# A change to a kernel

A Trainium2 kernel in Tile for eight cores. Each change is traced through the code before it is run; then its result is given, and at the end why.

## The inputs

From the reference program:

~~~python
D_MODEL = 2048
BATCH = 1
SEQ = 256
DEPTH = 1
D_MIX = D_MODEL
D_FOX = D_MIX // 2
D_HGRN = D_MIX - D_FOX
FOX_HEADS = 8
FOX_HEAD_DIM = D_FOX // FOX_HEADS
HGRN_EXPAND = 128
HGRN_HEADS = D_HGRN // HGRN_EXPAND
HGRN_DV = D_HGRN // HGRN_HEADS
D_FF = 5632
CONV_WIDTH = 3
PLE_DIM = 256
Q_BLOCK = 128
CHUNK = 64
EPS = 1e-6
OFF_FOX_K = D_FOX
OFF_FOX_V = 2 * D_FOX
OFF_FOX_F = 3 * D_FOX
OFF_HG_Q = OFF_FOX_F + FOX_HEADS
OFF_HG_F = OFF_HG_Q + D_HGRN
OFF_HG_I = OFF_HG_F + D_HGRN
OFF_HG_G = OFF_HG_I + D_HGRN
N_IN = OFF_HG_G + D_HGRN
kernel_name = 'fox_hgrn2_parallel_hybrid_block'
_drawn_inputs = setup_float32
def setup_float32(seed: int = 0) -> dict:
    key = jax.random.key(0)
    ks = jax.random.split(key, 20)
    f32 = jnp.float32
    def nrm(k, shape, fan_in):
        return jax.random.normal(k, shape, f32) * fan_in ** -0.5
    def gain(k, shape):
        return 1.0 + 0.01 * jax.random.normal(k, shape, f32)
    return {
        'x': jax.random.normal(ks[0], (BATCH, SEQ, D_MODEL), f32),
        'p': jax.random.normal(ks[1], (DEPTH, BATCH, SEQ, PLE_DIM), f32),
        'g_mix_pre': gain(ks[2], (DEPTH, D_MODEL)),
        'w_in': nrm(ks[3], (DEPTH, D_MODEL, N_IN), D_MODEL),
        'b_fox_f': jax.random.uniform(ks[4], (DEPTH, FOX_HEADS), f32, minval=1.0, maxval=4.0),
        'w_hgrn_lb': 0.1 * jax.random.normal(ks[5], (DEPTH, D_HGRN), f32),
        'g_hgrn_out': gain(ks[6], (DEPTH, HGRN_DV)),
        'w_out': nrm(ks[7], (DEPTH, D_MIX, D_MODEL), D_MIX),
        'g_mix_post': gain(ks[8], (DEPTH, D_MODEL)),
        'g_ffn_pre': gain(ks[9], (DEPTH, D_MODEL)),
        'w_up': nrm(ks[10], (DEPTH, D_MODEL, 2 * D_FF), D_MODEL),
        'conv_w': nrm(ks[11], (DEPTH, CONV_WIDTH, 2 * D_FF), CONV_WIDTH),
        'conv_b': 0.01 * jax.random.normal(ks[12], (DEPTH, 2 * D_FF), f32),
        'w_down': nrm(ks[13], (DEPTH, D_FF, D_MODEL), D_FF),
        'g_ffn_post': gain(ks[14], (DEPTH, D_MODEL)),
        'g_ple_in': gain(ks[15], (DEPTH, D_MODEL)),
        'w_ple_gate': nrm(ks[16], (DEPTH, D_MODEL, D_MODEL), D_MODEL),
        'w_ple_proj': nrm(ks[17], (DEPTH, PLE_DIM, D_MODEL), PLE_DIM),
        'g_ple_post': gain(ks[18], (DEPTH, D_MODEL)),
    }
def setup_float32(seed=0):
    import zlib
    import numpy as np
    out = dict(_drawn_inputs(seed))
    spreads = {}
    factors = {'g_mix_pre': 3.495,
     'g_hgrn_out': 34.377,
     'g_mix_post': 35.768,
     'g_ffn_pre': 40.4,
     'conv_b': 41.867,
     'g_ffn_post': 184.293,
     'g_ple_in': 175.018,
     'g_ple_post': 200.0}
    for name, (base, spread) in spreads.items():
        noise = np.random.default_rng([zlib.crc32(name.encode()), seed]).standard_normal(out[name].shape)
        drawn = base * np.exp(spread * noise) if base else spread * noise
        out[name] = __import__('jax').numpy.asarray(drawn.astype(out[name].dtype))
    for name, factor in factors.items():
        out[name] = (out[name] * factor).astype(out[name].dtype)
    return out
def setup_inputs():
    return {k: jnp.asarray(v).astype(jnp.bfloat16) for k, v in setup_float32(0).items()}
~~~

## The kernel

This version passes the check below.

~~~python
import numpy as np
import concourse.bass as bass
from concourse import mybir
from concourse.libnrt import PhysicalAddress, get_dma_mask_from_physical, logical_to_physical_core_id
ACTF = mybir.ActivationFunctionType
ALU = mybir.AluOpType
AX = mybir.AxisListType
BF = mybir.dt.bfloat16
HF = mybir.dt.float16
F32 = mybir.dt.float32
EPS = 1e-6
D = 2048
G8 = [list(range(8))]
HS = (64, 32, 16, 8, 4, 2, 1)
def input_shard_spec():
    a = ("core_a", "core_b", "hbm")
    return {
        "x": (None, None, "hbm"),
        "w_in": (None, "hbm", None),
        "g_mix_pre": (None, "hbm"),
        "w_out": (None, None, a),
        "w_down": (None, a, None),
        "w_ple_gate": (None, None, a),
        "w_ple_proj": (None, None, a),
        "g_mix_post": (None, a),
        "g_ffn_pre": (None, a),
        "g_ffn_post": (None, a),
        "g_ple_in": (None, a),
        "g_ple_post": (None, a),
    }
def _constants():
    t = np.arange(128)
    s = t[:, None]
    cols = [s > t]
    for h in HS:
        mid = t - t % (2 * h) + h - 1
        lower = (t % (2 * h)) < h
        cols.append(np.where(lower, (s > t) & (s <= mid), (s > mid) & (s <= t)))
    cols.append(s <= t)
    s32, t32 = np.arange(128)[:, None] % 32, np.arange(32)[None, :]
    for h in HS[2:]:
        same = (s32 // (2 * h)) == (t32 // (2 * h))
        cols.append(same & (s32 % (2 * h) < h) & (t32 % (2 * h) >= h))
    cols.append(s32 == t32)
    cols.append(np.where(s < t, -1e30, 0.0))
    return np.concatenate(cols, axis=1).astype(mybir.dt.np(BF))
def kernel(tc, ins, outs):
    nc = tc.nc
    pid = nc.sync.partition_id()
    E = mybir.EngineType
    with (
        tc.sbuf_pool(name="sb", bufs=1) as sb,
        tc.sbuf_pool(name="wk", bufs=2) as wk,
        tc.psum_pool(name="ps", bufs=1) as pp,
        tc.manual_schedule(engines={E.PE, E.Activation, E.DVE, E.Pool, E.SP}),
    ):
        _body(tc, nc, ins, outs, pid, sb, wk, pp)
def _body(tc, nc, ins, outs, pid, sb, wk, pp):
    act, vec, pool, pe, sp = nc.scalar, nc.vector, nc.gpsimd, nc.tensor, nc.sync
    share = {"fs00": "Yh0", "fs01": "Yf0", "fs10": "Yh1", "fs11": "Yf1", "fr00": "w_k", "fr01": "w_hg",
             "fr10": "w_v", "fr11": "x", "HP00": "w_hf", "HP01": "w_if", "HP10": "w_hq", "HP11": "w_q", "OT0": "EK", "OT1": "EQ", "HG": "EB",  "w_mx": "hT",
             "w_g": "w_o", "aT0": "prod", "uc0": "cst", "cb0": "snd0", "cb1": "snd1", "cb2": "snd2",
             "mg_m0": "r_hf", "mg_m1": "r_hq", "h_m0": "gg", "h_m1": "ge", "mg_f0": "r_k", "mg_f1": "r_hg",
             "h_f0": "r_v", "h_f1": "r_if", "t_z0": "gs", "t_z1": "ro", "u_z0": "r_q", "u_z1": "rB", "z0": "zt", "z1": "ab",
             "r2B0": "qT", "r2B1": "kT", "xs": "diag", "hs0": "lf", "hs1": "kk", "di": "ja0", "t_q": "t_hq", "t_k": "t_hq", "t_hg": "t_hq"}
    def S(name, shape, dt=BF):
        return sb.tile(shape, dt, name=name, tag=share.get(name, name))
    def W(name, shape, dt=BF):
        return wk.tile(shape, dt, name=name)
    def P(bank, name, shape, dt=F32):
        return pp.tile(shape, dt, name=name, tag=f"b{bank}")
    def mm(out, lhsT, rhs, start, stop):
        return pe.matmul(out, lhsT, rhs, start=start, stop=stop, skip_group_check=True)
    def after(inst, other):
        tc.add_manual_dep(inst.ins, other.ins.name,
                          mybir.DependencyInfo(mybir.DependencyClass.Sync, mybir.DependencyReason.DATA),
                          reason="placed by hand")
    epst = S("epst", [128, 1], F32)
    vec.memset(epst[:], EPS)
    def rsqrt(out, ssum, n):
        act.activation(out, ssum, ACTF.Ln, scale=1.0 / n, bias=epst[:])
        act.activation(out, out, ACTF.Exp, scale=-0.5)
    pair = pid // 2
    x = S("x", [128, 2, 1024])
    xsrc = ins["x"][0].rearrange("(a p) f -> p a f", p=128)
    for a in range(2):
        act.dma_start(out=x[:, a, :], in_=xsrc[:, a, :])
    act.preload_act_table_set("natural_log_exp_and_others")
    gv = S("gv", [13, 128])
    sp.dma_start(out=gv[0:8, :], in_=ins["g_mix_pre"][0].rearrange("(k f) -> k f", f=128))
    const = nc.inline_tensor(_constants(), name="mix_consts")
    cst = S("cst", list(const.shape))
    c_seg = cst[:, 0:1024]
    c_pre = cst[:, 1024:1152]
    c_msk = cst[:, 1152:1344]
    c_cau = cst[:, 1344:1472]
    win = ins["w_in"][0].rearrange("(kt p) n -> p kt n", p=128)
    def load_in(name, off, gate=None, n=256):
        t = S(name, [128, 8, n])
        d = sp.dma_start(out=t[:, :, 0:256], in_=win[:, :, bass.ds(pair * 256 + off, 256)])
        if gate is not None:
            after(d, gate)
        return t
    w_hf = load_in("w_hf", 4104)
    w_hq = load_in("w_hq", 3080)
    mine = {e: e.partition_id() % 2 for e in (act, vec)}
    other = {e: (e.partition_id() + 1) % 2 for e in (act, vec)}
    ident = S("ident", [128, 128])
    pool.memset(ident[:], 1.0)
    pool.affine_select(ident[:], ident[:], pattern=[[1, 128]], base=0, channel_multiplier=-1,
                       compare_op=ALU.is_equal, fill=0.0)
    identf = S("identf", [128, 128], F32)
    pool.tensor_copy(identf[:], ident[:])
    identh = S("identh", [128, 128], HF)
    pool.tensor_copy(identh[:], ident[:])
    onec = S("onec", [128, 256])
    pool.memset(onec[:], 1.0)
    c_one = onec[:, 0:128]
    onef = S("onef", [128, 128], F32)
    pool.memset(onef[:], 1.0)
    def warm(bank, n):
        pw = P(bank, "pwarm", [128, 256])
        for _ in range(n):
            mm(pw[:], c_one, onec[:], True, True)
    AT = S("AT", [128, 2, 128], HF)
    pool.memset(AT[:], 0.0)
    Yh = [S(f"Yh{b}", [128, 8, 128], HF) for b in range(2)]
    Yf = [S(f"Yf{b}", [128, 8, 128], HF) for b in range(2)]
    STm = [S(f"STm{b}", [128, 8, 3], F32) for b in range(2)]
    H = [[S(f"H{b}{m}", [128, 8, 128], HF) for m in range(2)] for b in range(2)]
    fs = [[S(f"fs{b}{p}", [128, 8, 128]) for p in range(2)] for b in range(2)]
    def gather(cc, sem, dst, src):
        send(cc, sem, dst, src)()
    def send(cc, sem, dst, src):
        inc = cc.remote_dma_broadcast_einops(dst, src, remote_sem=sem, repeat="R p f -> S p R f")
        return lambda: cc.wait_inc(sem, inc, acquire=[dst])
    names = ("ss", "hf", "hq", "if", "q", "k", "hg", "v")
    xc = S("xc", [128, 2, 2, 256])
    width = {"ss": 2, "if": 258}
    recv = {n: S("r_" + n, [128, width.get(n, 256)], F32) for n in names}
    flat = [t[:] for t in Yh + Yf] + [STm[0][:], STm[1][:], H[0][0][:], H[1][0][:]] + [recv[n][:] for n in names] + [xc[:, 1], H[0][1][:], H[1][1][:]]
    with tc.collective(replica_groups=G8, shared_outs=flat, sems=len(flat)) as cc:
        def sendbuf(n):
            w = width.get(n, 256)
            return sb.tile([128, w], F32, name="s_" + n, tag=f"snd{names.index(n) % 3}")
        def swap(n, src):
            sem = cc.sems[8 + names.index(n)]
            for arm in tc.SwitchCoreId([mybir.EngineType.Pool], n=128):
                dst = logical_to_physical_core_id(arm.logical ^ 1, arm.node_id_4, trn_type="TRN2")
                pa = PhysicalAddress.from_phys(dst)
                cc.remote_dma(recv[n][:], src[:], remote_sem=sem, pid=pa.pnc, routing_id=pa.rid,
                              dma_engine_mask=get_dma_mask_from_physical(arm.pa.phys, dst))
            cc.wait_inc(sem, 16, acquire=[recv[n][:]])
        def swap_x(sem):
            for arm in tc.SwitchCoreId([mybir.EngineType.Pool], n=128):
                rank = arm.logical % 8
                dst = logical_to_physical_core_id(arm.logical ^ 1, arm.node_id_4, trn_type="TRN2")
                pa = PhysicalAddress.from_phys(dst)
                c = 256 * ((rank ^ 1) % 4)
                for h in range(2):
                    cc.remote_dma(xc[:, 1, h], x[:, h, c : c + 256], remote_sem=sem, pid=pa.pnc, routing_id=pa.rid,
                                  dma_engine_mask=get_dma_mask_from_physical(arm.pa.phys, dst))
            cc.wait_inc(sem, 32, acquire=[xc[:, 1]])
        ss = S("ss", [128, 2, 2], F32)
        s0 = S("s0", [128, 2], F32)
        rx = S("rx", [128, 2], F32)
        warm(5, 9)
        pg = P(6, "pg", [128, 8], BF)
        pe.transpose(pg[:], gv[0:8, :], ident[0:8, 0:8])
        gT = S("gT", [128, 8], F32)
        hT_ = S("hT", [128, 8, 256], HF)
        hT = [hT_[:, k, :] for k in range(8)]
        ptx = [P(g, f"ptx{g}", [128, 4, 128], BF) for g in range(4)]
        def evac(g):
            a, k0 = g // 2, 4 * (g % 2)
            o = hT_[:, k0 : k0 + 4, 128 * a : 128 * a + 128]
            if g != 1:
                vec.tensor_tensor(o, ptx[g][:], gT[:, k0 : k0 + 4].unsqueeze(2).to_broadcast([128, 4, 128]), ALU.mult)
            else:
                for k in range(4):
                    act.activation(o[:, k, :], ptx[g][:, k, :], ACTF.Copy, scale=gT[:, k0 + k : k0 + k + 1])
        for a in range(2):
            for kt in range(8):
                pe.transpose(ptx[2 * a + kt // 4][:, kt % 4, :], x[:, a, 128 * kt : 128 * kt + 128], ident[:])
        def square(a):
            ja = S(f"ja{a}", [128, 512])
            jv = S(f"jv{a}", [128, 512])
            act.activation(ja[:], x[:, a, 0:512], ACTF.Square, accum_out=ss[:, a, 0:1])
            return vec.scalar_tensor_tensor(jv[:], x[:, a, 512:1024], 1.0, x[:, a, 512:1024], ALU.mult, ALU.mult,
                                            accum_out=ss[:, a, 1:2])
        sq = square(0)
        vec.tensor_copy(gT[:], pg[:])
        evac(0)
        evac(1)
        evac(2)
        evac(3)
        square(1)
        sso = sendbuf("ss")
        vec.tensor_tensor(sso[:], ss[:, :, 0], ss[:, :, 1], ALU.add)
        swap("ss", sso)
        w_if = load_in("w_if", 5128, sq, 258)
        def tokmajor(bank, name, w, hook=None):
            ps = P(bank, name, [128, 2, 256])
            for b in range(2):
                if b and hook:
                    hook()
                for kt in range(8):
                    m = mm(ps[:, b, :], hT[kt][:, 128 * b : 128 * b + 128], w[:, kt, 0:256], b == 0 and kt == 0, kt == 7)
            return ps, m
        def featmajor(bank, name, w):
            ps = P(bank, name, [128, 2, 256])
            for h in range(2):
                for kt in range(8):
                    m = mm(ps[:, h, :], w[:, kt, 128 * h : 128 * h + 128], hT[kt], h == 0 and kt == 0, kt == 7)
            return ps, m
        def tok(ps, e, which, b=None):
            c = bass.ds(which[e] * 128, 128)
            return ps[:, :, c] if b is None else ps[:, b, c]
        def send_feat(n, ps):
            o = sendbuf(n)
            act.copy(o[:].unsqueeze(1), ps[:, bass.ds(other[act], 1), :])
            swap(n, o)
        def sum_feat(n, ps):
            t = S(f"t_{n}", [128, 256], F32)
            vec.tensor_tensor(t[:].unsqueeze(1), ps[:, bass.ds(mine[vec], 1), :], recv[n][:].unsqueeze(1), ALU.add)
            return t
        pz, m_hf = tokmajor(4, "pz_hf", w_hf)
        d = sp.dma_start(out=w_if[:, :, 256:258], in_=win[:, :, bass.ds(pair * 2 + 3072, 2)])
        after(d, m_hf)
        for i, n in enumerate(("g_ffn_pre", "g_ple_in")):
            d = sp.dma_start(out=gv[8 + 2 * i : 10 + 2 * i, :], in_=ins[n][0].rearrange("(k f) -> k f", f=128))
            after(d, m_hf)
        d = sp.dma_start(out=gv[12:13, :], in_=ins["g_hgrn_out"][0:1, :])
        after(d, m_hf)
        bfox = S("bfox", [128, 1])
        d = sp.dma_start(out=bfox[:], in_=ins["b_fox_f"][0:1, bass.ds(pid, 1)].to_broadcast([128, 1]))
        after(d, m_hf)
        d = sp.dma_start(out=cst[:], in_=const[:, :])
        after(d, m_hf)
        w_q = load_in("w_q", 0, m_hf)
        s_hf = sendbuf("hf")
        act.copy(s_hf[:].rearrange("p (b c) -> p b c", b=2), tok(pz, act, other))
        swap("hf", s_hf)
        vec.tensor_tensor(s0[:], sso[:], recv["ss"][:], ALU.add)
        rsqrt(rx[:], s0[:], D)
        diag = S("diag", [128, 2, 128], F32)
        for a in range(2):
            vec.tensor_scalar(diag[:, a, :], ident[:], rx[:, a : a + 1], None, ALU.mult)
        ps_hq, m_hq = featmajor(7, "ps_hq", w_hq)
        send_feat("hq", ps_hq)
        prB = P(6, "prB", [128, 2, 128])
        for a in range(2):
            m_rb = mm(prB[:, a, :], onef[:], diag[:, a, :], True, True)
        w_hg = load_in("w_hg", 6152, m_rb)
        rB = S("rB", [128, 256], F32)
        zt = S("zt", [128, 2, 128], F32)
        ab = S("ab", [128, 2, 128], F32)
        zm = S("zm", [128, 2, 128], F32)
        lf = S("lf", [128, 2, 128], HF)
        kk = S("kk", [128, 2, 128], HF)
        vec.tensor_tensor(zt[:], tok(pz, vec, mine), recv["hf"][:].rearrange("p (b c) -> p b c", b=2), ALU.add)
        for b in range(2):
            vec.tensor_scalar(zt[:, b], zt[:, b], rx[:, b : b + 1], None, ALU.mult)
        act.activation(ab[:], zt[:], ACTF.Abs)
        act.activation(ab[:], ab[:], ACTF.Exp, scale=-1.0)
        act.activation(ab[:], ab[:], ACTF.Ln, bias=1.0)
        vec.tensor_scalar(zm[:], zt[:], 0.0, -1.0, ALU.max, ALU.mult)
        vec.tensor_copy(rB[:], prB[:].rearrange("p a t -> p (a t)"))
        pz_if, _ = tokmajor(5, "pz_if", w_if)
        pf = P(0, "pf", [128, 2, 2])
        for b in range(2):
            for kt in range(8):
                m_if = mm(pf[:, b, :], hT[kt][:, 128 * b : 128 * b + 128], w_if[:, kt, 256:258], b == 0 and kt == 0, kt == 7)
        w_k = load_in("w_k", 1024, m_if)
        s_if = sendbuf("if")
        vec.scalar_tensor_tensor(lf[:], zt[:], 0.0, ab[:], ALU.min, ALU.subtract)
        vec.tensor_tensor(zm[:], zm[:], ab[:], ALU.subtract)
        zf = S("zf", [128, 2, 1], F32)
        vec.tensor_copy(s_if[:, 256:258].unsqueeze(2), pf[:, :, bass.ds(other[vec], 1)])
        vec.tensor_copy(zf[:], pf[:, :, bass.ds(mine[vec], 1)])
        act.activation(kk[:], zm[:], ACTF.Exp)
        qT = S("qT", [128, 2, 128], HF)
        t_hq = sum_feat("hq", ps_hq)
        vec.tensor_tensor(qT[:].rearrange("p b t -> p (b t)"), t_hq[:], rB[:], ALU.mult)
        s_i = s_if[:, 0:256].rearrange("p (b c) -> p b c", b=2)
        for b in range(2):
            act.activation(s_i[:, b], tok(pz_if, act, other, b), ACTF.Copy, scale=rx[:, b : b + 1])
        swap("if", s_if)
        EB = S("EB", [128, 2, 8, 128], HF)
        for b in range(2):
            for c in range(2):
                pD = P(2 * b + c, f"pD{b}{c}", [128, 512])
                if b == 1 and c == 0:
                    mm(pD[:, 0:128], lf[:, b, :], c_pre, True, True)
                    mm(pD[:, 128:512], lf[:, b, :], c_seg[:, 128:512], True, True)
                else:
                    mm(pD[:], lf[:, b, :], c_seg[:, 512 * c : 512 * c + 512], True, True)
                act.activation(EB[:, b, 4 * c : 4 * c + 4, :].rearrange("p l t -> p (l t)"), pD[:], ACTF.Exp)
        pkT = P(4, "pkT", [128, 2, 128], HF)
        for b in range(2):
            pe.transpose(pkT[:, b, :], kk[:, b, :], identh[:])
        kT = S("kT", [128, 2, 128], HF)
        vec.tensor_copy(kT[:], pkT[:])
        ps_q, m_q = featmajor(6, "ps_q", w_q)
        w_v = load_in("w_v", 2048, m_q)
        send_feat("q", ps_q)
        EK = S("EK", [128, 2, 8, 128], HF)
        EQ = S("EQ", [128, 2, 8, 128], HF)
        def products(e, b, c, which=(0, 1)):
            for dst, src, skip in [((EK, kT, 1), (EQ, qT, 0))[i] for i in which]:
                l0 = 1 if c == 0 and b == skip else 4 * c
                l1 = 4 * c + 4
                e.tensor_tensor(dst[:, b, l0:l1, :], EB[:, b, l0:l1, :],
                                src[:, b, :].unsqueeze(1).to_broadcast([128, l1 - l0, 128]), ALU.mult)
        ps_hg, m_hg = featmajor(4, "ps_hg", w_hg)
        send_feat("hg", ps_hg)
        products(vec, 0, 0)
        products(vec, 0, 1)
        fa = S("fa", [128, 2], F32)
        lff = S("lff", [128, 2], HF)
        zf_ = zf[:, :, 0]
        bfx = S("bfx", [128, 1], F32)
        vec.tensor_copy(bfx[:], bfox[:])
        vec.tensor_tensor(zf_, zf_, recv["if"][:, 256:258], ALU.add)
        for b in range(2):
            vec.tensor_scalar(zf[:, b, :], zf[:, b, :], rx[:, b : b + 1], bfx[:], ALU.mult, ALU.add)
        act.activation(fa[:], zf_, ACTF.Abs)
        act.activation(fa[:], fa[:], ACTF.Exp, scale=-1.0)
        act.activation(fa[:], fa[:], ACTF.Ln, bias=1.0)
        products(vec, 1, 0)
        products(vec, 1, 1)
        ps_k, m_k = featmajor(7, "ps_k", w_k)
        w_o = S("w_o", [128, 16, 256])
        osrc = ins["w_out"][0].rearrange("(kt p) n -> p kt n", p=128)
        d = sp.dma_start(out=xc[:, 0], in_=xsrc[:, :, bass.ds((pid % 4) * 256, 256)])
        after(d, m_hg)
        def load_o(gate, q):
            d = sp.dma_start(out=w_o[:, 8 * q : 8 * q + 8, :], in_=osrc[:, 8 * q : 8 * q + 8, :])
            after(d, gate)
        load_o(m_hg, 0)
        load_o(m_k, 1)
        send_feat("k", ps_k)
        t_q = sum_feat("q", ps_q)
        fq = S("fq", [128, 256], HF)
        vec.scalar_tensor_tensor(fq[:], t_q[:], float(128 ** -0.5), rB[:], ALU.mult, ALU.mult)
        vec.tensor_scalar(zf_, zf_, 0.0, -1.0, ALU.min, ALU.mult)
        vec.tensor_tensor(lff[:], zf_, fa[:], ALU.add)
        iv = S("iv", [128, 2, 128], HF)
        r_i = recv["if"][:, 0:256].rearrange("p (b c) -> p b c", b=2)
        for b in range(2):
            vec.scalar_tensor_tensor(iv[:, b], tok(pz_if, vec, mine, b), rx[:, b : b + 1], r_i[:, b], ALU.mult, ALU.add)
        t_hg = sum_feat("hg", ps_hg)
        gg = S("gg", [128, 256], F32)
        ge = S("ge", [128, 256], F32)
        vec.tensor_tensor(gg[:], t_hg[:], rB[:], ALU.mult)
        fk = S("fk", [128, 256], HF)
        pAd = P(1, "pAd", [128, 2, 6, 32])
        for b in range(2):
            for g in range(4):
                sl = slice(32 * g, 32 * g + 32)
                mm(pAd[sl, b, 5, :], kT[:, b, sl], qT[:, b, sl], True, True)
                for l in range(5):
                    mm(pAd[sl, b, l, :], EK[:, b, 3 + l, sl], EQ[:, b, 3 + l, sl], True, True)
        pA = P(0, "pA", [128, 3, 128])
        for b in range(2):
            mm(pA[0:64, 1 + b, 64:128], EK[:, b, 1, 0:64], EQ[:, b, 1, 64:128], True, True)
            mm(pA[0:32, 1 + b, 32:64], EK[:, b, 2, 0:32], EQ[:, b, 2, 32:64], True, True)
            mm(pA[64:96, 1 + b, 96:128], EK[:, b, 2, 64:96], EQ[:, b, 2, 96:128], True, True)
        m_sc = mm(pA[:, 0, :], EK[:, 0, 0, :], EQ[:, 1, 0, :], True, True)
        prod = S("prod", [128, 2, 192], F32)
        red = S("red", [128, 2, 32], F32)
        vec.tensor_tensor(prod[:], pAd[:].rearrange("p b l t -> p b (l t)"),
                          c_msk.unsqueeze(1).to_broadcast([128, 2, 192]), ALU.mult)
        t_k = sum_feat("k", ps_k)
        vec.tensor_tensor(fk[:], t_k[:], rB[:], ALU.mult)
        vec.tensor_reduce(red[:], prod[:].rearrange("p b (l t) -> p b t l", l=6), AX.X, ALU.add)
        A01 = S("A01", [128, 128], HF)
        act.copy(AT[0:64, :, 64:128], pA[0:64, 1:3, 64:128])
        act.copy(AT[0:32, :, 32:64], pA[0:32, 1:3, 32:64])
        act.copy(AT[64:96, :, 96:128], pA[64:96, 1:3, 96:128])
        act.copy(A01[:], pA[:, 0, :])
        act.activation(ge[:], gg[:], ACTF.Abs)
        act.activation(ge[:], ge[:], ACTF.Exp, scale=-1.0)
        act.activation(ge[:], ge[:], ACTF.Ln, bias=1.0)
        pS = P(3, "pS", [128, 384])
        bc = lambda b: lff[:, b : b + 1].to_broadcast([128, 128])
        mm(pS[:, 0:128], bc(0), c_pre, True, False)
        mm(pS[:, 128:256], bc(0), c_pre, False, False)
        mm(pS[:, 256:384], bc(0), c_one, False, False)
        mm(pS[:, 256:384], bc(1), c_pre, False, False)
        mm(pS[:, 0:128], ident[:], c_cau, False, False)
        m_s = mm(pS[:, 256:384], ident[:], c_cau, False, False)
        nmx = S("nmx", [128, 2], F32)
        sm = S("sm", [128, 2], F32)
        Pr = S("Pr", [128, 384], HF)
        rng = (slice(0, 128), slice(128, 384))
        pO = P(0, "pO", [128, 2, 128])
        pg2 = P(6, "pg2", [128, 13], BF)
        pe.transpose(pg2[:], gv[:], ident[0:13, 0:13])
        gT2 = S("gT2", [128, 5], F32)
        def hook():
            mm(pS[:, 0:128], fq[:, 0:128], fk[:, 0:128], False, True)
            mm(pS[:, 128:384], fq[:, 128:256], fk[:], False, True)
        pz_v, m_v = tokmajor(2, "pz_v", w_v, hook)
        for b in range(2):
            vec.tensor_reduce(nmx[:, b : b + 1], pS[:, rng[b]], AX.X, ALU.max, negate=True)
        for g in range(4):
            sl = slice(32 * g, 32 * g + 32)
            vec.tensor_copy(AT[sl, :, 32 * g : 32 * g + 32], red[sl, :, :])
        s_v = sendbuf("v")
        r_v = recv["v"][:].rearrange("p (b c) -> p b c", b=2)
        for b in range(2):
            act.activation(Pr[:, rng[b]], pS[:, rng[b]], ACTF.Exp, bias=nmx[:, b : b + 1], accum_out=sm[:, b : b + 1])
            if b == 0:
                act.copy(s_v[:].rearrange("p (b c) -> p b c", b=2), tok(pz_v, act, other))
        swap("v", s_v)
        swap_x(cc.sems[16])
        mm(pO[:, 0, :], iv[:, 0, :], AT[:, 0, :], True, True)
        mm(pO[:, 1, :], iv[:, 0, :], A01[:], False, False)
        mm(pO[:, 1, :], iv[:, 1, :], AT[:, 1, :], False, True)
        vec.tensor_copy(gT2[:], pg2[:, 8:13])
        vec.scalar_tensor_tensor(ge[:], gg[:], 0.0, ge[:], ALU.min, ALU.subtract)
        osq = S("osq", [128, 256])
        pO_ = pO[:].rearrange("p b t -> p (b t)")
        gs = S("gs", [128, 256], F32)
        vec.scalar_tensor_tensor(gs[:], gg[:], gT2[:, 4:5], pO_, ALU.mult, ALU.mult)
        act.activation(osq[:], pO_, ACTF.Square)
        pR = P(1, "pR", [128, 256])
        mm(pR[:], c_one, osq[:], True, True)
        ro = S("ro", [128, 256], F32)
        act.activation(ro[:], pR[:], ACTF.Ln, scale=1.0 / 128, bias=epst[:])
        vec.reciprocal(sm[:], sm[:])
        for b in range(2):
            vec.tensor_scalar(Pr[:, rng[b]], Pr[:, rng[b]], sm[:, b : b + 1], None, ALU.mult)
        pPT = P(5, "pPT", [128, 3, 128], HF)
        for j in range(3):
            pe.transpose(pPT[:, j, :], Pr[:, 128 * j : 128 * j + 128], identh[:])
        vs = S("vs", [128, 2, 128], F32)
        vv = S("vv", [128, 2, 128], HF)
        vec.tensor_tensor(vs[:], tok(pz_v, vec, mine), r_v, ALU.add)
        PT = S("PT", [128, 3, 128], HF)
        act.copy(PT[:], pPT[:])
        vec.scalar_tensor_tensor(ro[:], ro[:], -0.5, ge[:], ALU.mult, ALU.add)
        for b in range(2):
            vec.tensor_scalar(vv[:, b], vs[:, b], rx[:, b : b + 1], None, ALU.mult)
        act.activation(ro[:], ro[:], ACTF.Exp)
        warm(3, 8)
        pY = P(6, "pY", [128, 2, 128])
        mm(pY[:, 0, :], vv[:, 0, :], PT[:, 0, :], True, True)
        mm(pY[:, 1, :], vv[:, 0, :], PT[:, 1, :], False, False)
        mm(pY[:, 1, :], vv[:, 1, :], PT[:, 2, :], False, True)
        yhg = S("yhg", [128, 256], HF)
        yfx = S("yfx", [128, 256], HF)
        y_hg = vec.tensor_tensor(yhg[:], gs[:], ro[:], ALU.mult)
        y_done = act.copy(yfx[:], pY[:].rearrange("p b t -> p (b t)"))
        for b in range(2):
            gather(cc, cc.sems[b], Yh[b][:], yhg[:, 128 * b : 128 * b + 128])
            gather(cc, cc.sems[2 + b], Yf[b][:], yfx[:, 128 * b : 128 * b + 128])
        warm(3, 14)
        xo = S("xo", [128, 2, 256])
        vpid = vec.partition_id()
        from_partner = (vpid % 2 + vpid // 4) % 2
        vec.tensor_copy(xo[:].unsqueeze(1), xc[:, bass.ds(from_partner, 1)])
        sc = S("sc", [128, 2], F32)
        sci = S("sci", [128, 2], F32)
        lsc = S("lsc", [128, 2], F32)
        xs = S("xs", [128, 2, 256], HF)
        di = S("di", [128, 2, 128], F32)
        vec.tensor_scalar(sc[:], rx[:], 16.0, None, ALU.min)
        act.activation(lsc[:], sc[:], ACTF.Ln)
        vec.reciprocal(sci[:], sc[:])
        for b in range(2):
            vec.tensor_scalar(xs[:, b, :], xo[:, b, :], sc[:, b : b + 1], None, ALU.mult)
            vec.tensor_scalar(di[:, b, :], ident[:], sci[:, b : b + 1], None, ALU.mult)
        def load(gate, out, in_):
            d = sp.dma_start(out=out, in_=in_)
            after(d, gate)
        w_u = S("w_u", [128, 16, 2, 704])
        usrc = ins["w_up"][0].rearrange("(kt p) n -> p kt n", p=128)
        def load_u(gate, c0, c1, q0, q1, n):
            for q in range(q0, q1):
                k, half = n * (q // 2), q % 2
                load(gate, w_u[:, k : k + n, half, c0:c1], usrc[:, k : k + n, bass.ds(pid * 704 + 5632 * half + c0, c1 - c0)])
        gp = {n: S(n, [128, 256]) for n in ("g_mix_post", "g_ffn_post", "g_ple_post")}
        load(m_hg, gp["g_mix_post"][:], ins["g_mix_post"][0:1, :].to_broadcast([128, 256]))
        cwr = S("cwr", [8, 704])
        pt = S("pt", [128, 2, 256])
        w_pr = S("w_pr", [128, 2, 256])
        for half in range(2):
            cols = bass.ds(pid * 704 + 5632 * half, 704)
            load(m_k, cwr[3 * half : 3 * half + 3, :], ins["conv_w"][0][:, cols])
            load(m_k, cwr[6 + half : 7 + half, :], ins["conv_b"][0:1, cols])
        load(m_k, pt[:], ins["p"][0, 0].rearrange("(a p) f -> p a f", p=128))
        load(m_k, w_pr[:], ins["w_ple_proj"][0].rearrange("(k p) n -> p k n", p=128))
        load_u(m_v, 0, 256, 0, 3, 4)
        load_u(y_done, 0, 256, 3, 5, 4)
        def stats(b, name, src, gpost, res):
            st = S(f"st_{name}{b}", [128, 3], F32)
            mg = S(f"mg_{name}{b}", [128, 256], F32)
            j1, j2, j3 = (W(f"j{i}", [128, 256]) for i in range(3))
            vec.tensor_tensor(mg[:], src, gpost, ALU.mult)
            act.activation(j1[:], src, ACTF.Square, accum_out=st[:, 0:1])
            vec.scalar_tensor_tensor(j2[:], mg[:], 2.0, res, ALU.mult, ALU.mult, accum_out=st[:, 1:2])
            m = act.activation(j3[:], mg[:], ACTF.Square, accum_out=st[:, 2:3])
            return st, mg, m
        def post_rstd(b, name, ST):
            rd = S(f"rd_{name}{b}", [128, 3], F32)
            r = S(f"r_{name}{b}", [128, 2], F32)
            vec.tensor_reduce(rd[:], ST[:].rearrange("p r f -> p f r"), AX.X, ALU.add)
            rsqrt(r[:, 0:1], rd[:, 0:1], D)
            return rd, r
        def pre_rstd(b, name, rd, r, ssq):
            q = S(f"q_{name}{b}", [128, 1], F32)
            vec.scalar_tensor_tensor(q[:], rd[:, 2:3], r[:, 0:1], rd[:, 1:2], ALU.mult, ALU.add)
            vec.scalar_tensor_tensor(q[:], q[:], r[:, 0:1], ssq, ALU.mult, ALU.add)
            rsqrt(r[:, 1:2], q[:], D)
            return q
        def residual(b, name, mg, r, res, dt=F32):
            h = S(f"h_{name}{b}", [128, 256], dt)
            vec.scalar_tensor_tensor(h[:], mg[:], r[:, 0:1], res, ALU.mult, ALU.add)
            return h
        def featurize(b, name, t, gpre, bank, dt, idn):
            pT = P(bank, f"pT_{name}{b}", [128, 2, 128], dt)
            o = S(f"o_{name}{b}", [128, 2, 128], dt)
            for m in range(2):
                pe.transpose(pT[:, m, :], t[:, 128 * m : 128 * m + 128], idn[:])
            d = vec.tensor_tensor(o[:], pT[:], gpre.unsqueeze(2).to_broadcast([128, 2, 128]), ALU.mult)
            return o, d, pT
        def project(b):
            pM = P(5 + b, f"pM{b}", [128, 256])
            for half, Y in ((1, Yh[b]), (0, Yf[b])):
                for k in range(8):
                    mm(pM[:], Y[:, k, :], w_o[:, 8 * half + k, :],
                       half == 1 and k == 0, half == 0 and k == 7)
            return pM
        def first(b):
            rd = S(f"rd_m{b}", [128, 3], F32)
            r = S(f"r_m{b}", [128, 3], F32)
            vec.tensor_reduce(rd[:], STm[b][:].rearrange("p r f -> p f r"), AX.X, ALU.add)
            act.activation(r[:, 0:1], rd[:, 0:1], ACTF.Ln, scale=1.0 / D, bias=epst[:])
            act.activation(r[:, 2:3], r[:, 0:1], ACTF.Exp, scale=-0.5, bias=lsc[:, b : b + 1])
            act.activation(r[:, 0:1], r[:, 0:1], ACTF.Exp, scale=-0.5)
            return rd, r
        hs = [S(f"hs{b}", [128, 256], HF) for b in range(2)]
        def turn_send(b, banks):
            o = S(f"o_m{b}", [128, 2, 128], HF)
            pTs, ds, waits = [], [], []
            for m in range(2):
                pT = P(banks[m], f"pT_m{b}{m}", [128, 128], HF)
                pe.transpose(pT[:], hs[b][:, 128 * m : 128 * m + 128], identh[:])
                pTs.append(pT)
            for m in range(2):
                ds.append(vec.tensor_scalar(o[:, m, :], pTs[m][:], gT2[:, m : m + 1], None, ALU.mult))
                waits.append(send(cc, cc.sems[(6 + b, 17 + b)[m]], H[b][m][:], o[:, m, :]))
            return pTs, ds, waits
        r2B = [S(f"r2B{b}", [128, 128], F32) for b in range(2)]
        def rows(b, bank):
            pr = P(bank, f"pr{b}", [128, 128])
            mm(pr[:], onef[:], di[:, b, :], True, True)
            vec.tensor_copy(r2B[b][:], pr[:])
        w_mx = S("w_mx", [128, 16, 128])
        ubank = ((0, 1, 2), (3, 4, 7))
        NS = (4, 4, 3)
        pU = [None, None]
        def up_banks(b):
            pU[b] = [P(ubank[b][i], f"pU{b}{i}", [128, 4, 128]) for i in range(3)]
        def up_mm(b, slot, kt):
            w = w_mx[:, kt, :] if slot == 10 else w_u[:, kt, slot % 2, 128 * (slot // 2) : 128 * (slot // 2) + 128]
            mm(pU[b][slot // 4][:, slot % 4, :], w, H[b][kt % 2][:, kt // 2, :],
               kt == 0 and slot % 4 == 0, kt == 15)
        def up(b, slots, k0, k1, kms=(0, 1)):
            for kt in (k for m in kms for k in range(k0 + m, k1, 2)):
                for slot in slots:
                    up_mm(b, slot, kt)
        og = S("og", [128, 2, 128], HF)
        h1, q1 = [None] * 2, [None] * 2
        pM0 = project(0)
        st0 = S("st_m0", [128, 3], F32)
        mg0 = S("mg_m0", [128, 256], F32)
        vec.tensor_tensor(mg0[:], pM0[:], gp["g_mix_post"][:], ALU.mult)
        j1, j2, j3 = (W(f"j{i}", [128, 256]) for i in range(3))
        act.activation(j1[:], pM0[:], ACTF.Square, accum_out=st0[:, 0:1])
        m0 = vec.scalar_tensor_tensor(j2[:], mg0[:], 2.0, xo[:, 0, :], ALU.mult, ALU.mult, accum_out=st0[:, 1:2])
        act.activation(j3[:], mg0[:], ACTF.Square, accum_out=st0[:, 2:3])
        gather(cc, cc.sems[4], STm[0][:], st0[:])
        load_u(m0, 0, 256, 5, 8, 4)
        pM1 = project(1)
        st1 = S("st_m1", [128, 3], F32)
        mg1 = S("mg_m1", [128, 256], F32)
        j1, j2, j3 = (W(f"j{i}", [128, 256]) for i in range(3))
        rd0, r0 = first(0)
        vec.tensor_tensor(mg1[:], pM1[:], gp["g_mix_post"][:], ALU.mult)
        vec.scalar_tensor_tensor(hs[0][:], mg0[:], r0[:, 2:3], xs[:, 0, :], ALU.mult, ALU.add)
        act.activation(j1[:], pM1[:], ACTF.Square, accum_out=st1[:, 0:1])
        vec.scalar_tensor_tensor(j2[:], mg1[:], 2.0, xo[:, 1, :], ALU.mult, ALU.mult, accum_out=st1[:, 1:2])
        act.activation(j3[:], mg1[:], ACTF.Square, accum_out=st1[:, 2:3])
        pcw = P(3, "pcw", [128, 6, 8], BF)
        for j in range(5):
            pe.transpose(pcw[:, j, :], cwr[:, 128 * j : 128 * j + 128], ident[0:8, 0:8])
        pe.transpose(pcw[0:64, 5, :], cwr[:, 640:704], ident[0:8, 0:8])
        pe.transpose(pcw[64:128, 5, :], cwr[:, 640:704], ident[0:8, 0:8])
        ppT = P(4, "ppT", [128, 2, 256], BF)
        for k in range(2):
            for a in range(2):
                pe.transpose(ppT[:, k, 128 * a : 128 * a + 128], pt[:, a, 128 * k : 128 * k + 128], ident[:])
        warm(1, 4)
        wait_st1 = send(cc, cc.sems[5], STm[1][:], st1[:])
        _, ds0, waits = turn_send(0, (5, 6))
        wait_st1()
        for w in waits:
            w()
        load_u(ds0[1], 256, 704, 0, 3, 2)
        pT = S("pT", [128, 2, 256])
        vec.tensor_copy(pT[:], ppT[:])
        q1[0] = pre_rstd(0, "m", rd0, r0, s0[:, 0:1])
        rd1, r1 = first(1)
        vec.tensor_scalar(di[:, 0, :], di[:, 0, :], r0[:, 1:2], None, ALU.mult)
        pE = P(7, "pE", [128, 2, 256])
        warm(1, 4)
        for b in range(2):
            for k in range(2):
                mm(pE[:, b, :], pT[:, k, 128 * b : 128 * b + 128], w_pr[:, k, :], b == 0 and k == 0, b == 1 and k == 1)
        warm(1, 1)
        vec.scalar_tensor_tensor(hs[1][:], mg1[:], r1[:, 2:3], xs[:, 1, :], ALU.mult, ALU.add)
        up_banks(0)
        up(0, range(4), 0, 16, (0,))
        rows(0, 5)
        pTm1, ds1, waits = turn_send(1, (5, 6))
        d1 = ds1[1]
        for w in waits:
            w()
        load_u(d1, 256, 704, 3, 16, 2)
        up(0, range(4), 0, 8, (1,))
        cw = S("cw", [128, 11, 4], F32)
        cwp = cw[:, 0:10, :].rearrange("p (j two) f -> p two j f", two=2)
        for half in range(2):
            vec.tensor_copy(cwp[:, half, :, 0:3], pcw[:, 0:5, 3 * half : 3 * half + 3])
            vec.tensor_copy(cwp[:, half, :, 3:4], pcw[:, 0:5, 6 + half : 7 + half])
            sl = slice(64 * half, 64 * half + 64)
            vec.tensor_copy(cw[sl, 10, 0:3], pcw[sl, 5, 3 * half : 3 * half + 3])
            vec.tensor_copy(cw[sl, 10, 3:4], pcw[sl, 5, 6 + half : 7 + half])
        cwh = S("cwh", [128, 11, 1], HF)
        vec.tensor_copy(cwh[:], cw[:, :, 1:2])
        q1[1] = pre_rstd(1, "m", rd1, r1, s0[:, 1:2])
        for m in range(2):
            vec.tensor_scalar(og[:, m, :], pTm1[m][:], gT2[:, 2 + m : 3 + m], None, ALU.mult)
        up(0, range(4), 8, 16, (1,))
        vec.tensor_scalar(di[:, 1, :], di[:, 1, :], r1[:, 1:2], None, ALU.mult)
        rows(1, 6)
        h1[0] = residual(0, "m", mg0, r0, xo[:, 0, :])
        h1[1] = residual(1, "m", mg1, r1, xo[:, 1, :])
        up_banks(1)
        up(1, range(4), 0, 16)
        eh = S("eh", [128, 2, 256], F32)
        act.copy(eh[:], pE[:])
        w_d = S("w_d", [128, 6, D])
        dsrc = ins["w_down"][0]
        for j in range(6):
            n = 64 if j == 5 else 128
            for e in range(128 // n):
                load(d1, w_d[n * e : n * e + n, j, :], dsrc[128 * j : 128 * j + n, :])
        w_g = S("w_g", [128, 16, 256])
        gsrc = ins["w_ple_gate"][0].rearrange("(kt p) n -> p kt n", p=128)
        for q in range(2):
            load(d1, w_g[:, 8 * q : 8 * q + 8, :], gsrc[:, 8 * q : 8 * q + 8, :])
        for n in ("g_ffn_post", "g_ple_post"):
            load(d1, gp[n][:], ins[n][0:1, :].to_broadcast([128, 256]))
    fr = [[S(f"fr{b}{p}", [128, 8, 128]) for p in range(2)] for b in range(2)]
    STf = [S(f"STf{b}", [128, 8, 6], F32) for b in range(2)]
    HP = [[S(f"HP{b}{m}", [128, 8, 128]) for m in range(2)] for b in range(2)]
    STz = [S(f"STz{b}", [128, 8, 1], F32) for b in range(2)]
    OT = [S(f"OT{b}", [128, 8, 256]) for b in range(2)]
    HG = S("HG", [128, 8, 256], HF)
    flat = [t[:] for u in (fr[0], fr[1], STf, HP[0], HP[1], STz, OT, [HG]) for t in u]
    with tc.collective(replica_groups=G8, shared_outs=flat, sems=17) as cc:
        hal = S("hal", [128, 11, 2], F32)
        hc = S("hc", [128, 11, 2], F32)
        hm = S("hm", [128, 11], F32)
        aT = [S(f"aT{b}", [128, 6, 128]) for b in range(2)]
        cbs, sgs = {}, {}
        def conv_head(b, i, then=None):
            n = NS[i]
            lo = 4 * i
            uc = S(f"uc{len(cbs) % 2}", [128, 4, 128], HF)
            cb = S(f"cb{len(cbs) % 3}", [128, 4, 128], HF)
            c1 = S("c1", [128, 4, 128], HF)
            c0 = S("c0", [128, 4, 128], HF)
            cbs[b, i] = cb
            vec.tensor_tensor(uc[:, 0:n, :], pU[b][i][:, 0:n, :], r2B[b][:].unsqueeze(1).to_broadcast([128, n, 128]), ALU.mult)
            if then:
                then()
            if b == 0:
                sl = slice(lo, lo + n)
                pool.tensor_copy(hal[:, sl, :], uc[:, 0:n, 126:128])
                pool.tensor_tensor(hc[:, sl, 0], hal[:, sl, 1], cw[:, sl, 1], ALU.mult)
                pool.tensor_tensor(hm[:, sl], hal[:, sl, 0], cw[:, sl, 0], ALU.mult)
                pool.tensor_tensor(hc[:, sl, 0], hc[:, sl, 0], hm[:, sl], ALU.add)
                pool.tensor_tensor(hc[:, sl, 1], hal[:, sl, 1], cw[:, sl, 0], ALU.mult)
            for s in range(n):
                w = cw[:, lo + s, :]
                if s % 2:
                    act.activation(cb[:, s, :], uc[:, s, :], ACTF.Identity, scale=w[:, 2:3], bias=w[:, 3:4])
                else:
                    vec.tensor_scalar(cb[:, s, :], uc[:, s, :], w[:, 2:3], w[:, 3:4], ALU.mult, ALU.add)
                if s % 2:
                    act.activation(c0[:, s, :], uc[:, s, :], ACTF.Copy, scale=w[:, 0:1])
                else:
                    vec.tensor_scalar(c0[:, s, :], uc[:, s, :], w[:, 0:1], None, ALU.mult)
            vec.tensor_tensor(c1[:, 0:n, :], uc[:, 0:n, :], cwh[:, lo : lo + n, :].to_broadcast([128, n, 128]), ALU.mult)
            vec.tensor_tensor(cb[:, 0:n, 1:128], cb[:, 0:n, 1:128], c1[:, 0:n, 0:127], ALU.add)
            vec.tensor_tensor(cb[:, 0:n, 2:128], cb[:, 0:n, 2:128], c0[:, 0:n, 0:126], ALU.add)
            if b == 1:
                vec.tensor_tensor(cb[:, 0:n, 0:2], cb[:, 0:n, 0:2], hc[:, lo : lo + n, :], ALU.add)
        def conv_silu(b, i):
            sg = W("sg", [128, 2, 128], HF)
            sgs[b, i] = sg
            act.activation(sg[:], cbs[b, i][:, 0 : 3 : 2, :], ACTF.Silu)
        def conv_mul(b, i):
            cb, sg = cbs[b, i], sgs[b, i]
            if i == 2:
                um = W("um", [64, 128], HF)
                vec.tensor_copy(um[:], cb[64:128, 2, :])
                vec.tensor_tensor(aT[b][:, 4, :], sg[:, 0, :], cb[:, 1, :], ALU.mult)
                vec.tensor_tensor(aT[b][0:64, 5, :], sg[0:64, 1, :], um[:], ALU.mult)
                vec.tensor_copy(aT[b][64:128, 5, :], aT[b][0:64, 5, :])
            else:
                vec.tensor_tensor(aT[b][:, 2 * i : 2 * i + 2, :], sg[:], cb[:, 1:4:2, :], ALU.mult)
        act.preload_act_table_set("silu_and_others")
        conv_head(0, 0)
        conv_silu(0, 0)
        for q in range(8):
            for half in range(2):
                pool.tensor_copy(w_mx[:, 2 * q : 2 * q + 2, 64 * half : 64 * half + 64],
                                 w_u[:, 2 * q : 2 * q + 2, half, 640:704])
        conv_head(1, 0, lambda: conv_mul(0, 0))
        conv_silu(1, 0)
        up(0, range(4, 10), 0, 8)
        up(0, range(4, 8), 8, 16)
        up(0, range(8, 10), 8, 16)
        up(0, (10,), 0, 16)
        conv_head(0, 1, lambda: conv_mul(1, 0))
        conv_silu(0, 1)
        conv_head(0, 2, lambda: conv_mul(0, 1))
        conv_silu(0, 2)
        up(1, range(4, 8), 0, 16)
        up(1, range(8, 11), 0, 16)
        dbank = ((0, 1, 2, 5), (3, 4, 7, 6))
        pds = {}
        def w_dc(c):
            return w_d[:].rearrange("p j (r q f) -> p j q r f", r=8, q=4)[:, :, c]
        def down(b, c):
            if c % 2 == 0:
                for e in (0, 1):
                    pds[b, c + e] = P(dbank[b][c + e], f"pd{b}{c + e}", [128, 8, 64])
                    sl = slice(64 * e, 64 * e + 64)
                    mm(pds[b, c + e][:].rearrange("p r f -> p (r f)"), aT[b][sl, 5, :], w_dc(c + e)[sl, 5], True, False)
            pd = pds[b, c]
            for j in range(5):
                mm(pd[:].rearrange("p r f -> p (r f)"), aT[b][:, j, :], w_dc(c)[:, j], False, j == 4)
            return pd
        def evacuate(b, c, pd, e):
            c2 = 64 * (c % 2)
            (act.copy if e is act else vec.tensor_copy)(
                fs[b][c // 2][:, :, c2 : c2 + 64], pd[:])
            if c % 2:
                p = c // 2
                sem = cc.sems[2 * b + p]
                inc = cc.remote_dma_broadcast_einops(fr[b][p][:], fs[b][p][:], remote_sem=sem,
                                                     rearrange="R P S F -> S P R F")
                cc.wait_inc(sem, inc, acquire=[fr[b][p][:]])
        mgf = [S(f"mg_f{b}", [128, 256], F32) for b in range(2)]
        stf = [S(f"st_f{b}", [128, 6], F32) for b in range(2)]
        of = [S(f"o_f{b}", [128, 2, 128]) for b in range(2)]
        def piece(b, m, bank):
            pF = P(bank, f"pF{b}{m}", [128, 128])
            for r in range(8):
                mm(pF[:], ident[:], fr[b][m][:, r, :], r == 0, r == 7)
            return pF
        def piece_stats(b, m, pF):
            cols = slice(128 * m, 128 * m + 128)
            j1, j2, j3 = (W(f"j{i}", [128, 256]) for i in range(3))
            mg, st = mgf[b][:, cols], stf[b]
            vec.tensor_tensor(mg, pF[:], gp["g_ffn_post"][:, cols], ALU.mult)
            act.activation(j1[:, 0:128], pF[:], ACTF.Square, accum_out=st[:, 3 * m : 3 * m + 1])
            vec.scalar_tensor_tensor(j2[:, 0:128], mg, 2.0, h1[b][:, cols], ALU.mult, ALU.mult,
                                     accum_out=st[:, 3 * m + 1 : 3 * m + 2])
            act.activation(j3[:, 0:128], mg, ACTF.Square, accum_out=st[:, 3 * m + 2 : 3 * m + 3])
        def stats_send(b):
            gather(cc, cc.sems[4 + b], STf[b][:], stf[b][:])
        def first_rstd(b):
            rd = S(f"rd_f{b}", [128, 3], F32)
            r = S(f"r_f{b}", [128, 2], F32)
            vec.tensor_reduce(rd[:], STf[b][:].rearrange("p r (q f) -> p f (r q)", f=3), AX.X, ALU.add)
            rsqrt(r[:, 0:1], rd[:, 0:1], D)
            return rd, r
        def piece_turn(b, m, t, bank, dt, idn):
            pT = P(bank, f"pT_f{b}{m}", [128, 128], dt)
            pe.transpose(pT[:], t[:, 128 * m : 128 * m + 128], idn[:])
            return pT
        def piece_send(b, m, pT):
            vec.tensor_scalar(of[b][:, m, :], pT[:], gT2[:, 2 + m : 3 + m], None, ALU.mult)
            gather(cc, cc.sems[((6, 16), (7, 13))[b][m]], HP[b][m][:], of[b][:, m, :])
        def piece_mm(pG, b, m, k0=0, k1=8):
            for k in range(k0, k1):
                mm(pG[:], HP[b][m][:, k, :], w_g[:, 2 * k + m, :], m == 0 and k == 0, m == 1 and k == 7)
        def ple_mm(pG, X, k0=0, k1=16):
            for kt in range(k0, k1):
                mm(pG[:], X[:, kt // 2, 128 * (kt % 2) : 128 * (kt % 2) + 128], w_g[:, kt, :], kt == 0, kt == 15)
        def gated(b, t):
            z = S(f"z{b}", [128, 256], F32)
            jz = W("j0", [128, 256])
            st = S(f"st_z{b}", [128, 1], F32)
            vec.tensor_tensor(z[:], t[:], eh[:, b, :], ALU.mult)
            vec.scalar_tensor_tensor(jz[:], z[:], 1.0, z[:], ALU.mult, ALU.mult, accum_out=st[:])
            gather(cc, cc.sems[8 + b], STz[b][:], st[:])
            return z
        def gain(z):
            vec.tensor_tensor(z[:], z[:], gp["g_ple_post"][:], ALU.mult)
        def final_rstd(b):
            rd = S(f"rd_z{b}", [128, 1], F32)
            r = S(f"r_z{b}", [128, 1], F32)
            vec.tensor_reduce(rd[:], STz[b][:].rearrange("p r f -> p f r"), AX.X, ALU.add)
            rsqrt(r[:], rd[:], D)
            return r
        def finish(b, z, r, h2):
            ot = S(f"ot{b}", [128, 256])
            vec.scalar_tensor_tensor(ot[:], z[:], r, h2[:], ALU.mult, ALU.add)
            n = 64 if b else 128
            for t in range(128 // n):
                sl = slice(n * t, n * t + n)
                gather(cc, cc.sems[10 + 4 * t * b + b], OT[b][sl], ot[sl])
                sp.dma_start(out=outs[0][0][128 * b + n * t : 128 * b + n * t + n, :],
                             in_=OT[b][sl].rearrange("p k f -> p (k f)"))
        gather(cc, cc.sems[12], HG[:], og[:].rearrange("p m t -> p (m t)"))
        conv_head(1, 1, lambda: conv_mul(0, 2))
        conv_silu(1, 1)
        pdA = [down(0, c) for c in range(4)]
        conv_head(1, 2, lambda: conv_mul(1, 1))
        evacuate(0, 0, pdA[0], act)
        conv_silu(1, 2)
        conv_mul(1, 2)
        evacuate(0, 1, pdA[1], act)
        evacuate(0, 2, pdA[2], vec)
        evacuate(0, 3, pdA[3], act)
        act.preload_act_table_set("natural_log_exp_and_others")
        pdB = [down(1, 0)]
        pF = [piece(0, m, (0, 1)[m]) for m in range(2)]
        evacuate(1, 0, pdB[0], act)
        for m in range(2):
            piece_stats(0, m, pF[m])
        stats_send(0)
        pdB += [down(1, 1)]
        evacuate(1, 1, pdB[1], act)
        pdB += [down(1, 2)]
        rdA, rA = first_rstd(0)
        hbA = residual(0, "fb", mgf[0], rA, h1[0][:], BF)
        pT = [piece_turn(0, m, hbA, (2, 5)[m], BF, ident) for m in range(2)]
        for m in range(2):
            piece_send(0, m, pT[m])
        pre_rstd(0, "f", rdA, rA, q1[0][:])
        h2A = residual(0, "f", mgf[0], rA, h1[0][:])
        evacuate(1, 2, pdB[2], vec)
        pdB += [down(1, 3)]
        evacuate(1, 3, pdB[3], act)
        act.preload_act_table_set("sigmoid_and_others")
        pGA = P(7, "pG0", [128, 256])
        pF1a = piece(1, 0, 3)
        piece_stats(1, 0, pF1a)
        piece_mm(pGA, 0, 0, 0, 4)
        pTa = piece_turn(1, 0, mgf[1], 4, F32, identf)
        piece_send(1, 0, pTa)
        piece_mm(pGA, 0, 0, 4, 8)
        piece_mm(pGA, 0, 1, 0, 3)
        pF1b = piece(1, 1, 0)
        piece_mm(pGA, 0, 1, 3, 8)
        mg, j4 = mgf[1][:, 128:256], W("j2", [128, 256])
        vec.tensor_tensor(mg, pF1b[:], gp["g_ffn_post"][:, 128:256], ALU.mult)
        j1 = W("j1", [128, 256])
        act.activation(j1[:, 0:128], pF1b[:], ACTF.Square, accum_out=stf[1][:, 3:4])
        tA = S("t_z0", [128, 256], F32)
        act.activation(tA[:], pGA[:], ACTF.Sigmoid, scale=rA[:, 1:2])
        act.preload_act_table_set("natural_log_exp_and_others")
        pTb = piece_turn(1, 1, mgf[1], 2, F32, identf)
        for i, (c, f) in enumerate(((h1[1][:, 128:256], 2.0), (mg, 1.0))):
            vec.scalar_tensor_tensor(j4[:, 0:128], mg, f, c, ALU.mult, ALU.mult, accum_out=stf[1][:, 4 + i : 5 + i])
        stats_send(1)
        piece_send(1, 1, pTb)
        zA = gated(0, tA)
        pGh = P(5, "pGh", [128, 256])
        ple_mm(pGh, HG)
        pGB = P(6, "pG1", [128, 256])
        piece_mm(pGB, 1, 0)
        piece_mm(pGB, 1, 1)
        rdB, rB_ = first_rstd(1)
        qr = S("qr", [128, 2], F32)
        rr = S("rr", [128, 2], F32)
        vec.tensor_reduce(qr[:, 1:2], STz[0][:].rearrange("p r f -> p f r"), AX.X, ALU.add)
        vec.scalar_tensor_tensor(qr[:, 0:1], rdB[:, 2:3], rB_[:, 0:1], rdB[:, 1:2], ALU.mult, ALU.add)
        vec.scalar_tensor_tensor(qr[:, 0:1], qr[:, 0:1], rB_[:, 0:1], q1[1][:], ALU.mult, ALU.add)
        rsqrt(rr[:], qr[:], D)
        gain(zA)
        act.preload_act_table_set("sigmoid_and_others")
        Gh = S("Gh", [128, 256], F32)
        vec.tensor_scalar(Gh[:], pGh[:], sci[:, 1:2], None, ALU.mult)
        finish(0, zA, rr[:, 1:2], h2A)
        h2B = residual(1, "f", mgf[1], rB_, h1[1][:])
        tB = S("t_z1", [128, 256], F32)
        vec.scalar_tensor_tensor(tB[:], pGB[:], rB_[:, 0:1], Gh[:], ALU.mult, ALU.add)
        act.activation(tB[:], tB[:], ACTF.Sigmoid, scale=rr[:, 0:1])
        act.preload_act_table_set("natural_log_exp_and_others")
        zB = gated(1, tB)
        gain(zB)
        finish(1, zB, final_rstd(1)[:], h2B)
~~~

## The check

Each version is built for the chip and then run in the instruction-level simulator with its race detector on. The run must end, and the outputs must be finite and agree with the reference within bounds. A version can fail by a data race, a semaphore race, a deadlock, NaN or inf, wrong values, a read of memory that it has not written, or a refusal by the build. The simulator fills memory that was never written with NaN and refuses most reads of bytes that still belong to an earlier tile. Tile gives a tile its slot at its first write; tiles of one tag take their slots in the order in which the code first writes them, while other ready work may be reordered; a deadlock over slots is found when the kernel is built.

## Change 1, to the kernel above

~~~diff
--- before.py
+++ after.py
@@ -612,9 +612,7 @@
         load_u(ds0[1], 256, 704, 0, 3, 2)
         pT = S("pT", [128, 2, 256])
         vec.tensor_copy(pT[:], ppT[:])
-        q1[0] = pre_rstd(0, "m", rd0, r0, s0[:, 0:1])
         rd1, r1 = first(1)
-        vec.tensor_scalar(di[:, 0, :], di[:, 0, :], r0[:, 1:2], None, ALU.mult)
         pE = P(7, "pE", [128, 2, 256])
         warm(1, 4)
         for b in range(2):
@@ -622,15 +620,18 @@
                 mm(pE[:, b, :], pT[:, k, 128 * b : 128 * b + 128], w_pr[:, k, :], b == 0 and k == 0, b == 1 and k == 1)
         warm(1, 1)
         vec.scalar_tensor_tensor(hs[1][:], mg1[:], r1[:, 2:3], xs[:, 1, :], ALU.mult, ALU.add)
+        q1[0] = pre_rstd(0, "m", rd0, r0, s0[:, 0:1])
+        vec.tensor_scalar(di[:, 0, :], di[:, 0, :], r0[:, 1:2], None, ALU.mult)
         up_banks(0)
-        up(0, range(4), 0, 16, (0,))
-        rows(0, 5)
+        up(0, range(4), 0, 8, (0,))
         pTm1, ds1, waits = turn_send(1, (5, 6))
         d1 = ds1[1]
         for w in waits:
             w()
         load_u(d1, 256, 704, 3, 16, 2)
+        up(0, range(4), 8, 16, (0,))
         up(0, range(4), 0, 8, (1,))
+        rows(0, 5)
         cw = S("cw", [128, 11, 4], F32)
         cwp = cw[:, 0:10, :].rearrange("p (j two) f -> p two j f", two=2)
         for half in range(2):
@@ -646,7 +647,7 @@
             vec.tensor_scalar(og[:, m, :], pTm1[m][:], gT2[:, 2 + m : 3 + m], None, ALU.mult)
         up(0, range(4), 8, 16, (1,))
         vec.tensor_scalar(di[:, 1, :], di[:, 1, :], r1[:, 1:2], None, ALU.mult)
-        rows(1, 6)
+        rows(1, 5)
         h1[0] = residual(0, "m", mg0, r0, xo[:, 0, :])
         h1[1] = residual(1, "m", mg1, r1, xo[:, 1, :])
         up_banks(1)
~~~

### Trace

1. The hunks, in order.
 - Hunk 1 removes `q1[0] = pre_rstd(0, "m", ...)` from before `first(1)` and the scaling of `di[:, 0, :]` by `r0[:, 1:2]` from after it.
 - Hunk 2a puts both lines back after the write of `hs[1]`.
 - Hunk 2b splits `up(0, range(4), 0, 16, (0,))` into kt 0..8 before `turn_send(1, (5, 6))` and 8..16 after `load_u`. PSUM banks 0..2 are involved.
 - Hunk 2c moves `rows(0, 5)` (tile `pr0`, tag b5) from before `turn_send(1, (5, 6))` to after the odd `up(0, range(4), 0, 8, (1,))`.
 - Hunk 3 changes `rows(1, 6)` to `rows(1, 5)`: tile `pr1` goes to tag b5 instead of b6.

2. Hunks 1 and 2a: does anything read `q1[0]`, `r0[:, 1:2]` or the scaled `di[:, 0, :]` in the gap? Between the old and new places stand `first(1)`, the `pE` matmuls, `warm` and the `hs[1]` write. `first(1)` makes `rd_m1` and `r_m1`; `hs[1]` reads `r1[:, 2:3]` and `xs[:, 1, :]`. None of them touches the moved values. `di[:, 0, :]` is read by `rows(0, ...)`, still later, and `q1[0]` only in the second collective. The move is clean.

3. Hunk 2b: does the accumulation order in bank 0 survive? `up` with kms (0,) and 0..8 issues kt 0, 2, 4, 6 for slots 0..3. The second call issues 8, 10, 12, 14; the odd calls follow with 1, 3, 5, 7 and 9..15. The start flag comes at `kt == 0 and slot % 4 == 0`, first of all, and stop at kt 15, last of all. The order within `pU00` is as before. Between the parts PE does two transposes into banks 5 and 6, another bank each, so the written-bits of bank 0 stay put. Even kt reads `H[0][0]` and odd kt `H[0][1]`, both waited on by `turn_send(0)`'s waits.

4. Hunk 2c, bank 5. Every PSUM pool tag has one slot (`tc.psum_pool(name="ps", bufs=1)`), and `P` uses `tag=f"b{bank}"`. The writes in tag b5 near here, in new code order, are `pM0`, `pT_m00` (from `turn_send(0, (5, 6))`), `pT_m10` (from `turn_send(1, (5, 6))`), `pr0`, `pr1`. Formerly `pr0` stood before `pT_m10`, and nothing in b5 followed `pT_m10` until the next collective's `pd` tiles.

5. Who reads `pT_m10`? First `vec.tensor_scalar(o[:, m, :], pTs[m][:], ...)` with m = 0 inside `turn_send`. A second reader stands further down: `vec.tensor_scalar(og[:, m, :], pTm1[m][:], gT2[:, 2 + m : 3 + m], None, ALU.mult)`, where `pTm1[0]` is `pT_m10`. That loop is unchanged and comes after the `cw` copies and `pre_rstd(1, ...)`, hence after the new place of `rows(0, 5)`.

6. What does `pr0` need? Its first write is `mm(pr[:], onef[:], di[:, b, :], True, True)` on PE. The b5 slot is free only when all accesses of `pT_m10` are done, the `og` read with m = 0 among them. So the PE matmul waits for that DVE instruction.

7. Can the DVE reach it? `rows` goes on with `vec.tensor_copy(r2B[b][:], pr[:])`, which needs that matmul's result. It stands on the DVE queue ahead of the `og` reads. Could the `og` read go first? The kernel opens with `tc.manual_schedule(engines={E.PE, E.Activation, E.DVE, E.Pool, E.SP})`, so the written order is kept on DVE and PE; the Trainium skill states that VectorE's queue is strict FIFO. The circle is: `pr0` matmul waits for release of `pT_m10`; release waits for the `og` read; the `og` read sits behind the `r2B[0]` copy; that copy waits for the `pr0` matmul.

8. Hunk 3: `pr1` in b5 comes after the `og` loop and needs `pr0` released by its `r2B[0]` copy, which precedes it. Bank 6 is left to `pT_m11`, read by `og` with m = 1. By itself this change makes no cycle. `di[:, 1, :]` is scaled just before it.

9. Weighing: values, accumulation flags and the moved reads hold. The one fault is the slot cycle on tag b5, met on every schedule that respects the manual order, and found while the kernel is built. The remaining doubt is only whether the scheduler would lift the `og` read past the copy, against the manual schedule. The forecast is a deadlock.

Verdict before the run: it deadlocks (chance of passing: 5 in 100).

### Result

The version deadlocked.

~~~text
concourse.bass_interp.DeadlockException: Deadlock detected!
Tile pr0_2185 (needed by I-2186, InstMatmult from kernel.py::73) is waiting for a slot of tag 'b5' of pool 'ps' (bufs=1); all of that tag's slots are held by pT_m10_2130.
If the tiles on a line above must be live at the same time, raise bufs= for their tag or give some of them another tag.
Core 0, ins I-2187, InstTensorCopy from kernel.py::560 deadlocked waiting for instruction I-2186, InstMatmult from kernel.py::73 to complete in instruction I-2187
Core 0, ins I-2189, InstTensorCopy from kernel.py::638 deadlocked waiting for instruction I-2187, InstTensorCopy from kernel.py::560 to start in instruction I-2189
Core 0, ins I-2190, InstTensorCopy from kernel.py::639 deadlocked waiting for instruction I-2189, InstTensorCopy from kernel.py::638 to start in instruction I-2190
Core 0, ins I-2191, InstTensorCopy from kernel.py::641 deadlocked waiting for instruction I-2189, InstTensorCopy from kernel.py::638 to start in instruction I-2191
Core 0, ins I-2191, InstTensorCopy from kernel.py::641 deadlocked waiting for instruction I-2190, InstTensorCopy from kernel.py::639 to start in instruction I-2191
Core 0, ins I-2192, InstTensorCopy from kernel.py::642 deadlocked waiting for instruction I-2189, InstTensorCopy from kernel.py::638 to start in instruction I-2192
Core 0, ins I-2192, InstTensorCopy from kernel.py::642 deadlocked waiting for instruction I-2191, InstTensorCopy from kernel.py::641 to start in instruction I-2192
Core 0, ins I-2192, InstTensorCopy from kernel.py::642 deadlocked waiting for instruction I-2190, InstTensorCopy from kernel.py::639 to start in instruction I-2192
Core 0, ins I-2193, InstTensorCopy from kernel.py::638 deadlocked waiting for instruction I-2189, InstTensorCopy from kernel.py::638 to start in instruction I-2193
Core 0, ins I-2193, InstTensorCopy from kernel.py::638 deadlocked waiting f
~~~

## Trying a fix

Step 7 found this circle. pr0_2185 is needed by I-2186, the matmul of `rows(0, 5)`; pT_m10_2130 holds tag b5; I-2187 is the `r2B[0]` copy. Bank 4 suits `pr0`: `ppT` is released by the `pT` copy, and `pU11` is first written later.

~~~diff
--- before.py
+++ after.py
@@ -632,5 +632,5 @@
         up(0, range(4), 8, 16, (0,))
         up(0, range(4), 0, 8, (1,))
-        rows(0, 5)
+        rows(0, 4)
         cw = S("cw", [128, 11, 4], F32)
         cwp = cw[:, 0:10, :].rearrange("p (j two) f -> p two j f", two=2)
~~~

In tag b4 the order becomes `ppT`, `pr0`, `pU11`. The only reader of `ppT` and the copy that releases `pr0` both stand before the next tile's first write, so no circle remains there. `pr1` in b5 follows both reads of `pT_m10`. A fault hidden behind the first is possible in the moved sends or loads, but the data order and the accumulation flags stay as traced. Chance of passing: 93 in 100.

The patched version passed the check.

The pass confirms that the patch cures the fault: `pr0` no longer needs the slot that `pT_m10` holds, and its late place stays. It gives up no part of the change. By the code, another place to mend is the order: `rows(0, 5)` after the `og` loop; that version was not run. The hunks were run only together, so none is proven alone, and the patched version was not run on a chip.

## Why change 1 failed

The rule is in the code: `tc.psum_pool(name="ps", bufs=1)` gives each tag one slot, and a new tile gets it only after the last access of the tile that holds it. `tc.manual_schedule(...)` keeps the written order on each engine. Before the change, `rows(0, 5)` stood ahead of `turn_send(1, (5, 6))`, so `pr0` had been read and its slot freed before `pT_m10` needed it.

On a chip. The build stops while the instructions are being ordered, so no program exists and nothing reaches a chip.

The trace in hindsight. The forecast was right. Steps 4 to 7 decided it and hold: the single slot of `b5`, the second reader of `pT_m10`, and the VectorE copy that stands ahead of that reader. Step 1 overstates one detail: `up(0, range(4), ...)` uses slots 0 to 3, and `slot // 4` is 0 for all of them, so the split calls write only `pU00` in bank 0, as step 3 says, and not banks 0..2. The doubt left in step 9, whether the `og` read might be lifted past the copy, is settled by the deadlock itself. The patched version keeps what steps 2, 3 and 8 cleared, the moved scaling, the split accumulation and `rows(1, 5)`, and it passes.

To carry over. When a write to a one-slot tag, in PSUM or SBUF, is moved under a manual schedule, find the last reader of the tile that then holds the slot, returned handles such as `pTm1` included. Check that nothing which must come before that reader, whether ahead of it on its own engine or waited for on another, needs the new tile or stands behind its first write on the writing engine.
